# A change to a kernel

A Trainium2 kernel in raw Bass. Each change is traced through the code before it is run; then its result is given, and at the end why.

## The inputs

From the reference program:

~~~python
D_MODEL = 1024
BATCH = 1
SEQ = 256
DEPTH = 1
MEM_LEN = 256
HD = 64
SB_HEADS = 8
FOX_HEADS = 8
MEM_HEADS = 4
MEM_HD = 128
D_SB = SB_HEADS * HD
D_FOX = FOX_HEADS * HD
D_MEM = MEM_HEADS * MEM_HD
N_BRANCH = 3
D_FF = 4 * D_MODEL
BLOCK_Q = 128
EPS = 1e-6
NEG_INF = -1e30
SPLITS = (D_SB, D_SB, D_SB, D_FOX, D_FOX, D_FOX, FOX_HEADS, D_MEM, N_BRANCH * D_MODEL)
D_IN = sum(SPLITS)
DEPTH_2 = 2
N_A_LAYERS = DEPTH_2 // 2
N_B_LAYERS = DEPTH_2 - N_A_LAYERS
Q_BLOCK = 128
NEG_INF_2 = -1e30
NORM_EPS = 1e-6
NSA_HEADS = 16
NSA_GROUPS = 4
NSA_HPG = NSA_HEADS // NSA_GROUPS
NSA_DH = 64
CMP_BLOCK = 32
CMP_STRIDE = 16
CMP_HIDDEN = 256
SLC_BLOCK = 64
SLC_TOP = 16
WINDOW = 512
FORCE_SCORE = 1e4
NSA_IN_WIDTH = NSA_HEADS * NSA_DH + 6 * NSA_GROUPS * NSA_DH + 3 * NSA_HEADS
MLA_HEADS = 8
QK_NOPE = 128
QK_ROPE = 64
MLA_V = 128
Q_LORA = 384
KV_LORA = 256
ROPE_THETA = 10000.0
FFN_HIDDEN = -(-8 * D_MODEL // (3 * 256)) * 256
_drawn_inputs = setup_inputs
def setup_inputs(seed=0):
    out = dict(first_inputs(seed))
    for name, value in second_inputs(seed + 1).items():
        if name != "x":
            out[name + "_2"] = value
    return out
def setup_inputs(seed=0):
    import zlib
    import numpy as np
    out = dict(_drawn_inputs(seed))
    spreads = {}
    factors = {'g_mix_norm': 4.832,
     'g_mem_norm': 8.0,
     'g_fox_q': 8.0,
     'g_fox_k': 8.0,
     'g_mem_q': 8.0,
     'g_mem_k': 8.0,
     'g_mlp_norm': 2.959,
     'a_attn_norm_2': 7.691,
     'a_q_norm_2': 8.0,
     'a_kcmp_norm_2': 8.0,
     'a_kslc_norm_2': 8.0,
     'a_kwin_norm_2': 8.0,
     'a_cmp_pos_k_2': 8.0,
     'a_cmp_pos_v_2': 8.0,
     'a_cmp_k_b1_2': 8.0,
     'a_cmp_v_b1_2': 38.463,
     'kv_norm_2': 8.0,
     'kv_c_norm_2': 8.0,
     'kv_k_norm_2': 8.0,
     'b_attn_norm_2': 8.0,
     'b_q_a_norm_2': 8.0,
     'b_q_norm_2': 8.0,
     'ffn_norm_2': 4.067}
    for name, (base, spread) in spreads.items():
        noise = np.random.default_rng([zlib.crc32(name.encode()), seed]).standard_normal(out[name].shape)
        drawn = base * np.exp(spread * noise) if base else spread * noise
        out[name] = jnp.asarray(drawn.astype(out[name].dtype))
    for name, factor in factors.items():
        out[name] = (out[name] * factor).astype(out[name].dtype)
    return out
~~~

## The kernel

This version passes the check below. Parts that the changes do not touch are left out, as marked.

~~~python
from contextlib import ExitStack
from itertools import zip_longest
import numpy as np
import concourse.bass as bass
from concourse import mybir
F32 = mybir.dt.float32
F32R = mybir.dt.float32r
BF16 = mybir.dt.bfloat16
ALU = mybir.AluOpType
ACT = mybir.ActivationFunctionType
AX = mybir.AxisListType.X
EPS = 1e-6
NEG = -1e30
T = 256
D = 1024
CH = 2048
R_RAW, R_CUT = 3, 3
# ... lines 18 to 29 left out
def ins(name, *a, **k):
    return lambda e: OPS[name](e, *a, **k)
# ... lines 32 to 44 left out
def plan():
    out, off = [], 0
    for name, kt, widths in GEMMS:
        mine = []
        for b, w in enumerate(widths):
            per = 8 if w <= 256 else 4
# ... lines 51 to 58 left out
def columns():
    at, n = {}, 0
    for name, w in [
# ... lines 62 to 68 stand in the diff
        n += w
    return at, n
# ... lines 71 to 77 stand in the diff
    streams = {n: [] for n in names}
    count = {n: 0 for n in names}
    seen = {n: {} for n in names}
    sems = {n: ctx.enter_context(nc.semaphore("s_" + n)) for n in names}
    def sem(name):
        sems[name] = ctx.enter_context(nc.semaphore("s_" + name))
        return name
    def emit(eng, fn, waits, inc=True):
        for tok in waits:
# ... lines 87 to 89 left out
            if seen[eng].get(s, 0) < v:
                seen[eng][s] = v
                streams[eng].append(lambda e, s=s, v=v: e.wait_ge(sems[s], v))
        if inc:
            count[eng] += 1
            streams[eng].append(lambda e: fn(e).then_inc(sems[eng], 1))
# ... lines 96 to 98 left out
    def pe(fn, *waits, inc=True):
        return emit("pe", fn, waits, inc)
    def act(fn, *waits):
        return emit("act", fn, waits)
    def dve(fn, *waits):
        return emit("dve", fn, waits)
    def pool(fn, *waits):
        return emit("pool", fn, waits)
    def dma(eng, s, out, in_, *waits):
        count[s] = count.get(s, 0) + 16
        emit(eng, lambda e: e.dma_start(out, in_).then_inc(sems[s], 16), waits, inc=False)
        return (s, count[s])
    nt = [0]
    def sb(stack, shape, dt=F32):
        nt[0] += 1
        return stack.enter_context(nc.sbuf_tensor(f"t{nt[0]}", shape, dt))
    def copy(out, in_, *waits, scale=1.0):
        return act(ins("activation", out, in_, ACT.Copy, scale=scale), *waits)
    def tt(out, a, b, op, *waits, on=None):
        return (on or dve)(ins("tensor_tensor", out, a, b, op), *waits)
    def bc(ap, n):
        return ap.unsqueeze(2).to_broadcast([ap.shape[0], ap.shape[1], n])
    def bm(ap, n):
        return ap.unsqueeze(1).to_broadcast([ap.shape[0], n, ap.shape[1]])
    bank = [ctx.enter_context(nc.psum_tensor(f"ps{i}", [128, 512], F32)) for i in range(8)]
    raw = sb(ctx, [128, R_RAW, CH])
    whi = sb(ctx, [128, R_CUT, CH], F32R)
    wlo = sb(ctx, [128, R_CUT, CH], F32R)
    X = sb(ctx, [128, 2, D])
    HT = (sb(ctx, [128, 8, T], F32R), sb(ctx, [128, 8, T], F32R))
    C = sb(ctx, [128, MASK0])
# ... lines 130 to 136 left out
    def cst(name, rows=128):
        a, w = COLS[name]
        return C[0:rows, a:a + w] if a < MASK0 else late[0][0:rows, a - LATE0:a - LATE0 + w]
    late = []
    ident = cst("ident")
    cmaskb, smaskb, cmpmb = maskb[:, 0:128], maskb[:, 128:256], maskb[:, 256:736]
    used = [0]
    def cols(n):
        used[0] += n
        assert used[0] <= 640, used
        return small[:, used[0] - n:used[0]]
    t_id = dma("sp", sem("d_i"), C[:, 0:128], c_d[:, 0:128])
    tx = {}
    for c in range(2):
        for h in range(2):
            cs = slice(c * 512, (c + 1) * 512)
            tx[h, c] = dma("sp", sem(f"d_x{h}{c}"), X[:, h, cs], x_d[0, h * 128:(h + 1) * 128, cs])
    sem("d_m")
    sem("d_g0"), sem("d_g1")
    for i in range(R_RAW):
        sem(f"d_w{i}")
    g_tok = {}
    def gain_load(i, *waits):
        if i <= G_FF1:
            g_tok[i] = dma("pool", f"d_g{i % 2}", gB[:, i % 2, :], g_d[i:i + 1, :].to_broadcast([128, D]), *waits)
    gain_load(0)
    t_half = pool(ins("memset", half_[:], -0.5))
    t_idb = dve(ins("tensor_copy", identb[:], ident), t_id)
    raw_free = [[] for _ in range(R_RAW)]
# ... lines 166 to 171 stand in the diff
            i = st["load"]
            name, b, k, n, w, off = chunks[i]
            src = w_d[off:off + 128 * n * w].rearrange("(p c) -> p c", p=128)
            loaded[i] = dma("sp", f"d_w{i % R_RAW}", raw[:, i % R_RAW, 0:n * w], src, *raw_free[i % R_RAW])
            raw_free[i % R_RAW] = None
            st["load"] += 1
    slot_of = {}
    def cut_next():
# ... lines 180 to 185 stand in the diff
            g = cst(weight_gain[name])
            for j in range(n):
# ... lines 188 to 195 left out
        cutdone[i] = [t1, t2]
# ... lines 197 to 205 left out
    post = []
    def run_post():
        old = post[:]
        post.clear()
        for f in old:
            f()
    bank_free = [[] for _ in range(8)]
    g_turn = [0]
    pending = []
    def put_off(f, n=1, at=None):
        pending.insert(len(pending) if at is None else at, (n, f))
# ... lines 217 to 240 left out
    def gemm(name, A, ready, evac, pairs=((0, 1), (2, 3)), only=None):
# ... lines 242 to 272 left out
    def gemm_t(name, A, ready, evac, only=None):
# ... lines 274 to 311 left out
        _, _, _, n, w, _ = chunks[i]
        s = slot_of[i]
        k0 = tbank()
# ... lines 315 to 322 left out
        cut_free[s] = [t]
        t = copy(tmp, o, t)
        bank_free[k0] = [t]
# ... lines 326 to 331 left out
        for _ in zip_longest(product(name, *a, only=(0,)), product(name, *a, only=(1,))):
# ... lines 333 to 336 left out
        for _ in g:
# ... lines 338 to 342 left out
    def transposes(srcs, waits):
        k = tbank()
        for j, s in enumerate(srcs):
            n = s.shape[1]
            rows = s.shape[0]
            t = pe(ins("transpose", bank[k][0:n, j * 128:j * 128 + rows], s, ident[0:rows, 0:rows]),
                   t_id, *waits, *bank_free[k], inc=j == len(srcs) - 1)
        return k, t
    def tsplit(src, kt, h, dst, k0, *waits, key=None):
        hi, lo = dst
        toks = {}
        for b in range(0, kt, 4):
            n = min(4, kt - b)
            k, t = transposes([src[:, (b + j) * 128:(b + j + 1) * 128] for j in range(n)], waits)
# ... lines 357 to 365 left out
    def rstd(ss, n, a, b, *waits, on=None):
        t = (on or dve)(ins("tensor_scalar", ss, ss, a, b, ALU.mult, ALU.add), *waits)
# ... lines 368 to 372 left out
    def square_sum(src, ss, *waits):
        t = act(ins("activation", sqx[:, 0:src.shape[1]], src, ACT.Square, accum_out=ss), *waits, *sqx_free)
        sqx_free[:] = [t]
        return t
    def row_rstd(p, toks, r=None):
# ... lines 378 to 380 left out
    def stage(src, h, c, gi, dst, toks, *waits):
        cs = slice(c * 512, (c + 1) * 512)
        if gi is None:
            put_off(lambda: toks.update(tsplit(src[:, h, cs], 4, h, dst, 4 * c, *waits)))
            return
        t = tt(tmpa[:, h, cs], src[:, h, cs], gB[:, gi % 2, cs], ALU.mult, g_tok[gi], *waits, *tmp_free[h, c])
        def later():
            toks.update(tsplit(tmpa[:, h, cs], 4, h, dst, 4 * c, t))
            tmp_free[h, c] = [pe_now()]
        put_off(later)
        return t
# ... lines 392 to 411 stand in the diff
            rdy = u["ready"]()
            if u["mask"] is not None:
                m, c0 = u["mask"]
                w = m.shape[1]
# ... lines 416 to 425 stand in the diff
            mx = u["max"]
            t1 = dve(ins("tensor_reduce", mx, v, AX, ALU.max, negate=True), t)
            sc = [1.0] * nh
            if "scale" in u:
                t1 = tt(mx, mx, u["scale"][0], ALU.mult, t1, u["scale"][1])
# ... lines 431 to 442 stand in the diff
                    srcs.append(P[i % np_][:, a * nk + c:a * nk + min(c + 128, nk)])
            k, t = transposes(srcs, [info[i]])
            p_free[i % np_] = [t]
            rows = srcs[0].shape[1]
# ... lines 447 to 451 left out
            bank_free[k] = [t]
# ... lines 453 to 479 stand in the diff
    sbq, sbk = sb(L0, [128, 4, T]), sb(L0, [128, 4, T])
    sbv = sb(L0, [128, 2, 512])
    fxq_, fxk_ = sb(L0, [128, 8, T]), sb(L0, [128, 8, T])
    fxq, fxk = fxq_[0:66, :, :], fxk_[0:66, :, :]
# ... lines 484 to 486 left out
    mqT, mkT = sb(L0, [128, 4, T]), sb(L0, [128, 4, T])
    mv = sb(L0, [128, 2, 512])
    o_sb = (sb(L0, [128, 4, T], F32R), sb(L0, [128, 4, T], F32R))
    M0 = ExitStack()
    stg = sb(M0, [128, 2, 528])
# ... lines 492 to 496 left out
    tc_ = dma("pool", sem("d_c"), C[:, 128:MASK0], c_d[:, 128:MASK0], loaded[1])
    gain_load(1)
    tm = dma("pool", "d_m", memx[:], mem_d.rearrange("o (h p) d -> p (o h) d", p=128))
    t_mask = dma("pool", sem("d_k"), mask_stage, c_d[:, MASK0:LATE0])
# ... lines 501 to 516 left out
    stg_free = [[], []]
# ... lines 518 to 525 left out
        rel = []
        post.append(lambda: rel.append(tt(out, v, bc(ss, hd), ALU.mult, t, *free)))
        return rel
    def pairs_T(src, n, h, dst, tok, scale=None, d0=0):
        k, t = transposes([src[:, j * 128:(j + 1) * 128] for j in range(n)], [tok])
        p = bank[k][:, 0:n * 128].rearrange("p (k t) -> p k t", t=128)
        t1 = copy(dst[:, d0:d0 + n, h * 128:(h + 1) * 128], p, t, scale=1.0 if scale is None else scale)
        bank_free[k] = [t1]
        return t1, t
    def aug_T(src, n, h, dst, tok, g, d0=0):
        out = []
        for b in range(0, n, 4):
            m = min(4, n - b)
            k, t = transposes([src[:, b + j, :] for j in range(m)], tok)
            p = bank[k][0:66, 0:m * 128].rearrange("p (k t) -> p k t", t=128)
            t1 = copy(dst[:, d0 + b:d0 + b + m, h * 128:(h + 1) * 128], p, t, scale=g)
            bank_free[k] = [t1]
            out.append(t1)
        return out, t
    def ev_sbqk(b, h, ps, t):
        src = (fxv, stg)[b]
        t1 = copy(src[:, h, 0:512], ps, t, tok0["r"], scale=r0[:, h:h + 1])
# ... lines 548 to 566 left out
        t1 = act(ins("activation", na, z, ACT.Abs), t0)
        t1 = act(ins("activation", e_, na, ACT.Exp, scale=-1.0), t1)
        t1 = act(ins("activation", l, e_, ACT.Ln, bias=1.0), t1)
        t1 = dve(ins("scalar_tensor_tensor", out=f, in0=z, scalar=0.0, in1=l, op0=ALU.min, op1=ALU.subtract), t1)
# ... lines 571 to 582 left out
        bank_free[k] = [tF]
# ... lines 584 to 594 left out
        a, bb = (1.0, 64 * EPS) if b == 0 else (1.0 / 64, EPS)
        rel = head_norm(ps, 8, 64, a, bb, v[:, :, 0:64], (r0[:, h:h + 1], tok0["r"]), t, *stg_free[h])
        fcol, ocol = (64, 65) if b == 0 else (65, 64)
        src = FT[:, h, 40:48] if b == 0 else FT[:, h, 48:56]
        t1 = pool(ins("tensor_copy", v[:, :, fcol], src), tok0["F"], *stg_free[h])
        t2 = pool(ins("memset", v[:, :, ocol], 1.0), *stg_free[h])
# ... lines 601 to 606 left out
    def g_T(src, n, h, dst, tok, g, d0=0):
        k, t = transposes([src[:, j * 128:(j + 1) * 128] for j in range(n)], [tok])
        p = bank[k][:, 0:n * 128].rearrange("p (k t) -> p k t", t=128)
        t1 = copy(dst[:, d0:d0 + n, h * 128:(h + 1) * 128], p, t, scale=g)
        bank_free[k] = [t1]
# ... lines 612 to 614 left out
        rel = head_norm(ps, 4, 128, 1.0, 128 * EPS, v, (r0[:, h:h + 1], tok0["r"]), t, *stg_free[h])
# ... lines 616 to 625 left out
        rel = head_norm(ps, 4, 128, 1.0 / 128, EPS, v, (rm[:, h:h + 1], t_rm), t, *stg_free[h])
# ... lines 627 to 682 left out
        for _ in g:
# ... lines 684 to 691 left out
        t1 = act(ins("activation", o, ps, ACT.Tanh, scale=rh[:, h:h + 1]), t, tok0["rh"], t_mem_used)
# ... lines 693 to 695 left out
    def tick():
        step()
        next(gate_gen, None)
    o_fx = (sb(L0, [128, 4, T], F32R), sb(L0, [128, 4, T], F32R))
    o_tok = tmpa[:, :, 0:512]
    sb_view = [[x[:, 2 * j:2 * j + 2, :].rearrange("p a t -> p (a t)") for j in range(2)] for x in (sbq, sbk)]
    def finish_into(dst, h, nh, dv, sums, done):
        def f(ob, t):
            r = cols(nh)
            t1 = dve(ins("reciprocal", r, sums), t)
            t2 = tt(dst.rearrange("p (n d) -> p n d", d=dv), ob[:, 0:nh * dv].rearrange("p (n d) -> p n d", d=dv),
                    bc(r, dv), ALU.mult, t1, *o_free[h])
            done(h, t2)
            return [t2]
        return f
    sb_used = pe_now()
    o_free = [[sb_used], [sb_used]]
    units = []
    def done_branch(i):
        def f(h, t):
            def later():
                t_oT[i].update(tsplit(o_tok[:, h, :], 4, h, o_fx if i == 1 else HT, 0, t))
                o_free[h] = tmp_free[h, 0] = tmp_free[h, 1] = [pe_now()]
            if i == 1:
                put_off(later, 2)
            else:
                after_gates.append(later)
        return f
    after_gates = []
    for h in range(2):
# ... lines 726 to 751 stand in the diff
        put_off(f)
# ... lines 753 to 765 left out
        t1 = tt(mtmp[:, h, :], ps, g, ALU.mult, t, tg, t_attn_used, *mt_free[h])
        t2 = t_mg[h, nb] = tt(o, o, mtmp[:, h, :], ALU.add, t1, t_mg[h, nb], on=pool if b % 3 == 1 else dve)
# ... lines 768 to 774 left out
    def residual(name, A, ready, nxt=(), scale=None):
        p, tq, toks = [cols(2), cols(2)], [], [{} for _ in nxt]
        last = [None]
        def ev_res(b, h, ps, t):
# ... lines 779 to 785 left out
            if not nxt:
                t_out.append(dma("sp", sem(f"d_o{h}{b}"), out_d[0, h * 128:(h + 1) * 128, cs], o, t1))
# ... lines 788 to 799 left out
    tc_ = dma("pool", sem("d_l"), late[0][:], c_d[:, LATE0:], nx[1][1])
    def ffn(up, down, kt, swiglu, nx, nxt):
        t_h, (r, t_r) = nx
# ... lines 803 to 852 left out
        F.close()
# ... lines 854 to 878 stand in the diff
    def dup_T(i, h, t1, t2):
        k, tp = transposes([dup[:, i, h, g, :, :].rearrange("p a d -> p (a d)") for g in range(4)], [t1, t2])
        p = bank[k][:, :].rearrange("p (g t) -> p g t", t=128)
        t3 = copy(KD[i][0:64, :, h * 128:(h + 1) * 128], p[0:64], tp)
        if h == 0:
            t4 = dve(ins("tensor_copy", KD[i][64:128, :, 0:127], p[64:128, :, 1:128]), tp)
        else:
# ... lines 886 to 901 stand in the diff
            rel = []
            for i in range(2):
                src = ps[:, i * 256:(i + 1) * 256].rearrange("p (g d) -> p g d", d=64)
                t1 = copy(dup[:, i, h, :, 0, :], src, t, t_r, scale=r[:, h:h + 1])
                t2 = pool(ins("tensor_copy", dup[:, i, h, :, 1, :], dup[:, i, h, :, 0, :]), t1)
                put_off(lambda i=i, t1=t1, t2=t2: dup_T(i, h, t1, t2), 2)
# ... lines 908 to 921 stand in the diff
    def ev_ngate(h, ps, t):
        o = ng[:, h, :]
        t1 = act(ins("activation", o, ps, ACT.Tanh, scale=rh[:, h:h + 1]), t, t_rh)
        t2 = dve(ins("tensor_scalar", o, o, 0.5, 0.5, ALU.mult, ALU.add), t1)
# ... lines 926 to 933 left out
    t_blk = []
    for i, pos in enumerate(("posk", "posv")):
        for g in range(4):
# ... lines 937 to 965 stand in the diff
        t = tt(y, x, x, ALU.mult, t)
# ... lines 967 to 969 left out
        def rest():
            t1 = dve(ins("tensor_scalar", y, y, 0.5, 0.5, ALU.mult, ALU.add), t)
            t1 = tt(y, x, y, ALU.mult, t1)
            def later():
                k, tp = transposes([y[:, 0:128], y[:, 128:256]], [t1])
# ... lines 975 to 982 left out
    def compressed(i):
        w2 = cst("w2k" if i == 0 else "w2v")
        ob = tbank()
# ... lines 986 to 994 left out
        t1 = act(ins("activation", sqx[0:60, 0:64], o, ACT.Square, accum_out=ss), t, *sqx_free)
        sqx_free[:] = [t1]
# ... lines 997 to 1007 stand in the diff
    put_off(lambda: compressed(1), at=1)
# ... lines 1009 to 1012 left out
    units = []
# ... lines 1014 to 1016 left out
    ORDER = (1, 2, 0)
    def fin_nsa(br, h, hg, sums):
        def f(ob, t):
            f8 = cols(8)
            g = ng[:, h, :].rearrange("p (n c) -> p n c", c=3)[:, hg * 8:(hg + 1) * 8, br]
            t1 = dve(ins("reciprocal", f8, sums), t)
            t1 = tt(f8, f8, g, ALU.mult, t1, tn["g", h])
            dst = ot[:, h, hg * 512:(hg + 1) * 512]
            o3 = ob[:, :].rearrange("p (n d) -> p n d", d=64)
            if br == ORDER[0]:
                t_ot[h, hg] = tt(dst.rearrange("p (n d) -> p n d", d=64), o3, bc(f8, 64), ALU.mult, t1)
                return [t_ot[h, hg]]
            tmp = ob_tmp[:, hg, :]
            t2 = tt(tmp.rearrange("p (n d) -> p n d", d=64), o3, bc(f8, 64), ALU.mult, t1, *ob_free[hg])
            t3 = t_ot[h, hg] = tt(dst, dst, tmp, ALU.add, t2, t_ot[h, hg], on=pool if br == ORDER[1] else dve)
            ob_free[hg] = [t3]
            if br == ORDER[2]:
                put_off(lambda: t_w.update(tsplit(dst, 4, h, *((o_lo, 0) if hg == 0 else (HT, 4)), t3, key=4 * hg)), 2)
            return [t2]
# ... lines 1036 to 1071 stand in the diff
    A = ExitStack()
    kpe = sb(A, [128, 2, 64])
    vv = sb(A, [128, 2, D])
    qn, kn = sb(A, [128, 8, T]), sb(A, [128, 8, T])
    low = (sb(A, [128, 5, T], F32R), sb(A, [128, 5, T], F32R))
    b0 = COLS["b1k"][0] - LATE0
    tabs = late[0][:, b0:b0 + 512].rearrange("p (i h j d) -> p i h j d", i=2, h=2, j=4)
    stg = sb(A, [128, 2, D])
    rk = sb(A, [128, 2, 64])
    qr, kr = sb(A, [64, 8, T]), sb(A, [64, 8, T])
    qraw = sb(A, [128, 2, 1536])
    knr = sb(A, [128, 2, D])
    t_h, (r, t_r) = nx
# ... lines 1085 to 1094 left out
    def rope(src, n, i, h, out, waits, on):
# ... lines 1096 to 1098 left out
        t = [tt(p[j], (x1, x2, x1, x2)[j], bm(tabs[:, i, h, j, :], n), ALU.mult, t_tab, *waits, *rt_free, *tmp_all(), on=on)
# ... lines 1100 to 1105 left out
    scl = {}
    ksum, qsum = cols(32), cols(32)
    def low_rank(k0, n, gcol, key):
        def f(b, h, ps, t):
            ss = cols(1)
            w = n * 128
            t1 = act(ins("activation", sqx[:, 0:w], ps[:, 0:w], ACT.Square, scale=r[:, h:h + 1], accum_out=ss), t, t_r,
                     *sqx_free)
            sqx_free[:] = [t1]
            if key == "c":
                ta["kc", h] = act(ins("activation", sqx[:, 256:320], ps[:, 256:320], ACT.Square, scale=r[:, h:h + 1],
                                      accum_out=ksum[:, h * 8:h * 8 + 1]), t, t_r, *sqx_free)
                sqx_free[:] = [ta["kc", h]]
                t1 = ta["kpe", h] = copy(kpe[:, h, :], ps[:, 256:320], t, t_r, scale=r[:, h:h + 1])
            c = tmpa[:, h, 512:512 + w] if key == "c" else tmpa[:, h, 0:w]
            t2 = tt(c, ps[:, 0:w], cst(gcol), ALU.mult, t1, tc_, *tmp_all())
            t3 = rstd(ss, 1, 1.0 / w, EPS, t1, on=pool)
            scl[key, h] = ss, tt(ss, ss, r[:, h:h + 1], ALU.mult, t3, on=pool)
            def later():
                ta.setdefault(key, {}).update(tsplit(c, n, h, low, k0, t2, key=0))
                tmp_free[h, key == "c"] = [pe_now()]
            put_off(later, 1 if key == "c" else 2)
            return [t1, t2]
# ... lines 1129 to 1148 left out
        kc, kn_ = ksum[:, h * 8:h * 8 + 1], ksum[:, 16 + h * 8:24 + h * 8]
# ... lines 1150 to 1153 left out
        t5 = tt(r3, rk[:, h, :].unsqueeze(1).to_broadcast([128, 8, 64]), bc(kn_, 64), ALU.mult, *ta["rk", h], t, *ro_free[h],
                *tmp_all(), on=pool)
# ... lines 1156 to 1167 left out
        dst = knr if b < 2 else vv
        s, t_s = scl["c", h]
        t1 = ta["kv", b, h] = copy(dst[:, h, (b % 2) * 512:(b % 2 + 1) * 512], ps, t, t_s, scale=s)
# ... lines 1171 to 1183 left out
        t1 = copy(o, ps, t, t_s, scale=s)
# ... lines 1185 to 1204 left out
    units = []
    t_w = {}
    om = stg
    def fin_mla(h, c, sums):
        def f(ob, t):
            f4 = cols(4)
            t1 = dve(ins("reciprocal", f4, sums), t)
            o = om[:, h, c * 512:(c + 1) * 512]
            t2 = tt(o.rearrange("p (n d) -> p n d", d=128), ob[:, :].rearrange("p (n d) -> p n d", d=128), bc(f4, 128),
                    ALU.mult, t1, *s_free[h])
            put_off(lambda: t_w.update(tsplit(o, 4, h, *((low, 0) if c == 0 else (HT, 4)), t2, key=4 * c)), 2)
            return [t2]
        return f
    def rdy_mla(h, c):
        return lambda: [*tq[h, c], *[t for a in range(h + 1) for t in tk[a, c]]]
    def vr_mla(h, c):
        return lambda: [ta["kv", 2 + c, a] for a in range(h + 1)]
    for c in range(2):
        for h in range(2):
# ... lines 1224 to 1241 stand in the diff
        for c in range(2):
            tmp_free[h, c] = [pe_now(), *rt_free]
# ... lines 1244 to 1246 left out
    for s, v in t_out:
        streams["sp"].append(lambda e, s=s, v=v: e.wait_ge(sems[s], v))
    with nc.Block() as block:
        @block.tensor
        def _(e):
# ... lines 1252 to 1254 left out
        def _(e):
# ... lines 1256 to 1275 left out
    br = [i["w_branch_sb"][0], i["w_branch_fox"][0], i["w_branch_mem"][0]]
# ... lines 1277 to 1296 left out
def constants(i):
    f = np.float32
    c = np.zeros((128, NCOL), f)
    def put(name, v):
        a, w = COLS[name]
        v = np.asarray(v, f)
        c[:v.shape[0], a:a + w] = v.reshape(v.shape[0], w)
# ... lines 1304 to 1312 left out
    j = np.arange(60) % 15
    own = (np.arange(60) // 15)[None, :] == np.arange(4)[:, None]
# ... lines 1315 to 1326 stand in the diff
    put("sin", np.sin(ang))
# ... lines 1328 to 1337 stand in the diff
    put_in("gqq", i["b_q_norm_2"][0, 0:128].reshape(128, 1))
    put_in("grk", np.broadcast_to(i["kv_k_norm_2"][128:192], (128, 64)))
# ... lines 1340 to 1347 left out
    put_in("w2v", i["a_cmp_v_w2_2"][0].reshape(2, 128, 64).transpose(1, 0, 2).reshape(128, 128))
    put_in("bf", np.broadcast_to(i["b_forget"][0], (128, 8)))
# ... lines 1350 to 1355 stand in the diff
    i = {n: np.asarray(v) for n, v in inputs.items()}
    chunks, total = plan()
# ... lines 1358 to 1365 left out
    for name, b, k, n, width, off in chunks:
        m = w[name][k * 128:(k + n) * 128, first[name, b]:first[name, b] + width]
        stream[off:off + 128 * n * width] = m.reshape(n, 128, width).transpose(1, 0, 2).ravel()
# ... lines 1369 to 1375 stand in the diff
    build(nc, *args, out)
    r = run_bass_kernel_spmd(nc, [{f"in_{n}": a for n, a in arrays.items()}], core_ids=[0])
    return r.results[0]["out_0"]
~~~

## The check

Each version is built for the chip and then run in the instruction-level simulator with its race detector on. The run must end, and the outputs must be finite and agree with the reference within bounds. A version can fail by a data race, a semaphore race, a deadlock, NaN or inf, wrong values, a read of memory that it has not written, or a refusal by the build. The simulator fills memory that was never written with NaN and refuses most reads of bytes that still belong to an earlier tile.

## Change 1, to the kernel above

~~~diff
--- before.py
+++ after.py
@@ -62,7 +62,7 @@
             ("ident", 128), ("negl", 128), ("negone", 128), ("upper", 128), ("one", 128), ("gfq", 1), ("gfk", 1),
             ("gmq", 1), ("gmk", 1), ("bf", 8),
             ("cmask", 128), ("smask", 128), ("cmpm", 480),
-            ("rowv", 2), ("qaug", 64), ("kaug", 4), ("caug", 2), ("cos", 64), ("sin", 64), ("gnq", 1), ("gnc", 1),
+            ("rowv", 2), ("cos", 64), ("sin", 64), ("gnq", 1), ("gnc", 1),
             ("gns", 1), ("gnw", 1), ("gkk", 1), ("gqq", 1), ("posk", 16), ("posv", 16), ("b1k", 256), ("b1v", 256), ("gkv", 8), ("gmla", 8),
             ("w2k", 128), ("w2v", 128), ("grk", 64), ("grq", 64), ("gkc", 256), ("gqa", 384)]:
         at[name] = (n, w)
@@ -71,7 +71,7 @@
 COLS, NCOL = columns()
 MASK0, LATE0 = COLS["cmask"][0], COLS["rowv"][0]
 G_MIX, G_MEM, G_MLP, G_NSA, G_FF0, G_FF1 = range(6)
-def build(nc, x_d, mem_d, w_d, c_d, g_d, out_d):
+def build(nc, x_d, mem_d, w_d, c_d, g_d, p_d, out_d):
     chunks, _ = plan()
     ctx = ExitStack()
     names = ["pe", "act", "dve", "pool", "sp"]
@@ -166,6 +166,7 @@
     cut_free = [[] for _ in range(R_CUT)]
     loaded, cutdone = {}, {}
     st = {"load": 0, "cut": 0}
+    plain = {"cmpk", "cmpv"}
     weight_gain = {"kva": "gkv", "qa": "gmla"}
     def fill():
         while st["load"] < len(chunks) and raw_free[st["load"] % R_RAW] is not None:
@@ -180,6 +181,8 @@
         i = st["cut"]
         name, b, k, n, w, off = chunks[i]
         st["cut"] += 1
+        if name in plain:
+            return
         s = slot_of[i] = i % R_CUT
         r, h, l = raw[:, i % R_RAW, 0:n * w], whi[:, s, 0:n * w], wlo[:, s, 0:n * w]
         if name in weight_gain:
@@ -392,20 +395,20 @@
     def pe_now():
         return ("pe", count["pe"])
     def attention(store, units, free, s_banks=(6, 7), o_banks=(2, 3), lag=1, tick=step):
-        run_post()
         P, PT = store
         np_, nt_, ns_ = len(P), len(PT), len(s_banks)
         p_free, pt_free = [free] * np_, [free] * nt_
         n = len(units)
         groups = []
         for u in units:
-            if u["group"] not in groups:
-                groups.append(u["group"])
+            for hd in u["heads"]:
+                if hd["group"] not in groups:
+                    groups.append(hd["group"])
         info = {}
         def stage_a(i):
             u = units[i]
             k = s_banks[i % ns_]
-            nk = u["heads"][0]["keys"]
+            nk = u["keys"]
             nh = len(u["heads"])
             v = bank[k][:, 0:nh * nk].rearrange("p (a k) -> p a k", k=nk)
             first = True
@@ -416,10 +419,12 @@
                 pe(ins("matmul", v[:, :, c0:c0 + w], identb[:], bm(m, nh), start=True, stop=False, skip_group_check=True),
                    t_idb, t_mask, *rdy, *bank_free[k], inc=False)
                 first = False
-            for a, hd in enumerate(u["heads"]):
-                o = bank[k][:, a * nk:(a + 1) * nk]
-                for z, (l, r) in enumerate(hd["products"]):
-                    end = z == len(hd["products"]) - 1 and a == nh - 1
+            for a, (c0, w, prods) in enumerate(u["products"]):
+                for z, (l, r) in enumerate(prods):
+                    o = bank[k][:, c0:c0 + w]
+                    if len(r.shape) == 3:
+                        o = o.rearrange("p (a k) -> p a k", a=r.shape[1])
+                    end = z == len(prods) - 1 and a == len(u["products"]) - 1
                     t = pe(ins("matmul", o, l, r, start=first, stop=end, skip_group_check=True),
                            *rdy, *bank_free[k], inc=end)
                     first = False
@@ -431,12 +436,12 @@
                 sc = [u["scale"][0][:, a:a + 1] for a in range(nh)]
             for a in range(nh):
                 t = act(ins("activation", P[i % np_][:, a * nk:(a + 1) * nk], bank[k][:, a * nk:(a + 1) * nk], ACT.Exp,
-                            bias=mx[:, a:a + 1], scale=sc[a], accum_out=u["sum"][:, a:a + 1]), t1, *p_free[i % np_])
+                            bias=mx[:, a:a + 1], scale=sc[a], accum_out=u["sum"][a]), t1, *p_free[i % np_])
             bank_free[k] = [t]
             info[i] = t
         def stage_b(i):
             u = units[i]
-            nk = u["heads"][0]["keys"]
+            nk = u["keys"]
             srcs = []
             for a in range(len(u["heads"])):
                 for c in range(0, nk, 128):
@@ -453,27 +458,34 @@
             info[i] = t
         def stage_c(i):
             u = units[i]
-            ob = o_banks[groups.index(u["group"]) % len(o_banks)]
             z = 0
             vrdy = u["vready"]()
             for hd in u["heads"]:
                 vs = hd["values"]
+                ob = o_banks[groups.index(hd["group"]) % len(o_banks)]
                 for c, (rows, v) in enumerate(vs):
-                    t = pe(ins("matmul", bank[ob][:, hd['o']:hd['o'] + v.shape[1]], PT[i % nt_][0:rows, z * 128:(z + 1) * 128], v, start=c == 0, stop=c == len(vs) - 1),
-                        info[i], *vrdy, *bank_free[ob],
-                        inc=hd is u["heads"][-1] and c == len(vs) - 1)
+                    t = pe(ins("matmul", bank[ob][:, hd['o']:hd['o'] + v.shape[1]],
+                               PT[i % nt_][0:rows, z * 128:(z + 1) * 128], v, start=c == 0, stop=c == len(vs) - 1),
+                           info[i], *vrdy, *bank_free[ob], inc=hd is u["heads"][-1] and c == len(vs) - 1)
                     z += 1
             pt_free[i % nt_] = [t]
-            if u["last"] is not None:
-                bank_free[ob] = u["last"](bank[ob], t)
+            for g, f in u["last"].items():
+                ob = o_banks[groups.index(g) % len(o_banks)]
+                bank_free[ob] = f(bank[ob], t)
         for i in range(n + lag + 1):
-            if i < n:
+            early = i < n and units[i].get("before") is not None
+            if early:
+                units[i]["before"]()
+            elif i < n:
                 stage_a(i)
             if 0 <= i - lag < n:
                 stage_b(i - lag)
             if 0 <= i - lag - 1 < n:
                 stage_c(i - lag - 1)
-            tick()
+            if early:
+                stage_a(i)
+            if i > 0:
+                tick()
         pending[:] = [(1, f) for _, f in pending]
     L0 = ExitStack()
     FT = sb(L0, [128, 2, 64])
@@ -726,26 +738,29 @@
         nkb, per = h + 1, 4 // (h + 1)
         sums = cols(8)
         for u0 in range(0, 8, per):
-            hs = []
+            hs, pr = [], []
             for n in range(u0, u0 + per):
-                hs.append(dict(products=[(fxq[:, n, h * 128:(h + 1) * 128], fxk[:, n, 0:128 * nkb])],
-                               keys=128 * nkb,
+                pr.append(((n - u0) * 128 * nkb, 128 * nkb, [(fxq[:, n, h * 128:(h + 1) * 128], fxk[:, n, 0:128 * nkb])]))
+                hs.append(dict(group=("fox", h),
                                values=[(128, fxv[:, b, n * 64:(n + 1) * 64]) for b in range(nkb)], o=n * 64))
-            units.append(dict(heads=hs, mask=(cmaskb, 128 * h), group=("fox", h), max=cols(per), sum=sums[:, u0:u0 + per],
+            units.append(dict(products=pr, heads=hs, keys=128 * nkb, mask=(cmaskb, 128 * h), max=cols(per),
+                              sum=[sums[:, n:n + 1] for n in range(u0, u0 + per)],
                               ready=lambda: [t for b in range(2) for g in range(2) for t in tok0["fx", b, g]],
                               vready=lambda: [tok0["fxv", 0], tok0["fxv", 1]],
-                              last=finish_into(o_tok[:, h, :], h, 8, 64, sums, done_branch(1))
-                              if u0 + per == 8 else None))
+                              last={("fox", h): finish_into(o_tok[:, h, :], h, 8, 64, sums, done_branch(1))}
+                              if u0 + per == 8 else {}))
     for h in range(2):
         sums = cols(4)
         for u0 in range(0, 4, 2):
-            hs = [dict(products=[(mqT[:, n, h * 128:(h + 1) * 128], mkT[:, n, :])], keys=256,
-                       values=[(128, mv[:, b, n * 128:(n + 1) * 128]) for b in range(2)], o=n * 128)
-                  for n in range(u0, u0 + 2)]
-            units.append(dict(heads=hs, mask=None, group=("mem", h), max=cols(2), sum=sums[:, u0:u0 + 2],
+            two = range(u0, u0 + 2)
+            pr = [((n - u0) * 256, 256, [(mqT[:, n, h * 128:(h + 1) * 128], mkT[:, n, :])]) for n in two]
+            hs = [dict(values=[(128, mv[:, b, n * 128:(n + 1) * 128]) for b in range(2)], o=n * 128, group=("mem", h))
+                  for n in two]
+            units.append(dict(products=pr, heads=hs, keys=256, mask=None, max=cols(2), sum=[sums[:, n:n + 1] for n in two],
                               ready=lambda: [tok0["mq", 0], tok0["mq", 1], tok0["mk", 0], tok0["mk", 1]],
                               vready=lambda: [tok0["mv", 0], tok0["mv", 1]],
-                              last=finish_into(o_tok[:, h, :], h, 4, 128, sums, done_branch(2)) if u0 == 2 else None))
+                              last={("mem", h): finish_into(o_tok[:, h, :], h, 4, 128, sums, done_branch(2))}
+                              if u0 == 2 else {}))
     attention(sb_view, units, [sb_used], tick=tick)
     run(gate_gen)
     for f in after_gates:
@@ -854,25 +869,27 @@
         return nx
     nx = ffn("up", "down", 32, False, nx, (G_NSA,))
     N = ExitStack()
-    nq = sb(N, [66, 16, T])
-    ks, kw = sb(N, [66, 4, T]), sb(N, [66, 4, T])
+    qA, qB = sb(N, [128, 8, T], F32R), sb(N, [72, 8, T], F32R)
+    kA, kB = sb(N, [128, 4, 2, T], F32R), sb(N, [72, 4, 2, T], F32R)
+    cA, cB = sb(N, [128, 60], F32R), sb(N, [72, 2, 60], F32R)
     vs_, vw = sb(N, [128, 2, 256]), sb(N, [128, 2, 256])
-    kcT = sb(N, [66, 60])
     vc = sb(N, [60, 64])
-    kst = sb(N, [60, 66])
+    kst = sb(N, [60, 128])
     ng = sb(N, [128, 2, 48])
-    stg = sb(N, [128, 2, 528])
+    stg = sb(N, [128, 2, 1024])
     hid = [sb(N, [128, 2, 60]) for _ in range(2)]
     N2 = ExitStack()
     KD = [sb(N2, [128, 4, T]) for _ in range(2)]
-    blk = sb(N2, [128, 16, 60])
-    blks = [(sb(N2, [128, 16, 60], F32R), sb(N2, [128, 16, 60], F32R)) for _ in range(2)]
+    blk = [sb(N2, [128, 16, 60]) for _ in range(2)]
     dup = sb(N2, [128, 2, 2, 4, 2, 64])
     gx, gy = sb(N2, [60, 2, 256]), sb(N2, [60, 2, 256])
     ngt = sb(N2, [48, T])
     t_h, (r, t_r) = nx
     rh = cols(2)
     t_rh = pool(ins("tensor_scalar", rh, r, 0.5, None, ALU.mult), t_r)
+    t_pos = [dma("pool", sem(f"d_p{i}"), dst[64:72].rearrange(f), p_d[:, a:b].bitcast(F32R), t_r)
+             for i, (dst, f, a, b) in enumerate(((qB, "p n t -> p (n t)", 0, 2048), (kB, "p g b t -> p (g b t)", 2048, 4096),
+                                                 (cB, "p g k -> p (g k)", 4096, 4216)))]
     tn = {}
     stg_free = [[], []]
     kd_tok = [[], []]
@@ -886,16 +903,32 @@
             t4 = dve(ins("tensor_copy", KD[i][64:128, :, 127:255], p[64:128, :, :]), tp)
         bank_free[k] = [t3, t4]
         kd_tok[i] += [t3, t4]
+    def stack_T(v, h, A, B, g, low, waits):
+        toks = []
+        for b in range(0, v.shape[1], 4):
+            k, t = transposes([v[:, b + j, :] for j in range(4)], waits)
+            p = bank[k][:, :].rearrange("p (n t) -> p n t", t=128)
+            a, bb = (x[:, b:b + 4, h * 128:(h + 1) * 128] for x in (A, B))
+            t1 = copy(a, p, t, tc_, scale=g)
+            t2 = pool(ins("tensor_copy", bb[0:64], a[0:64].bitcast(F32)), t1)
+            t3 = dve(ins("scalar_tensor_tensor", out=a[low], in0=p[low], scalar=g[low], in1=a[low].bitcast(F32),
+                         op0=ALU.mult, op1=ALU.subtract), t1, t2)
+            bank_free[k] = [t1, t3]
+            toks += [t2, t3]
+        return toks, t
+    LOW_Q, LOW_K = slice(64, 128), slice(0, 64)
     def ev_q(b, h, ps, t):
-        v = stg[:, h, :].rearrange("p (n d) -> p n d", d=66)
+        v = stg[:, h, :].rearrange("p (n d) -> p n d", d=128)
         rel = head_norm(ps, 8, 64, 1.0, 64 * EPS, v[:, :, 0:64], (r[:, h:h + 1], t_r), t, *stg_free[h])
-        a = h * 32 + b * 16
-        t1 = pool(ins("tensor_copy", v[:, :, 64:66], cst("qaug")[:, a:a + 16].rearrange('p (n c) -> p n c', c=2)),
-                  tc_, *stg_free[h])
+        both = []
+        post.append(lambda: both.append(pool(ins("tensor_copy", v[:, :, 64:128], v[:, :, 0:64]), *rel)))
         def later():
-            tn["q", b, h], tp = aug_T(v, 8, h, nq, [*rel, t1], cst("gnq", 66), d0=b * 8)
+            tn["q", b, h], tp = stack_T(v, h, qA, qB, cst("gnq"), LOW_Q, [*rel, *both])
             stg_free[h] = [tp]
-        put_off(later, 2)
+        if b == 0:
+            put_off(later, 2)
+        else:
+            tn["later", h] = later
         return rel
     def ev_nsa(b, h, ps, t):
         if b == 0:
@@ -908,14 +941,16 @@
                 rel = [t1]
             return rel
         else:
-            dst, dv, g = ((ks, vs_, "gns"), (kw, vw, "gnw"))[b - 1]
-            v = stg[:, h, 0:264].rearrange("p (n d) -> p n d", d=66)
+            br = b - 1
+            dv, g = ((vs_, "gns"), (vw, "gnw"))[br]
+            v = stg[:, h, 0:512].rearrange("p (n d) -> p n d", d=128)
             tn["v", b, h] = copy(dv[:, h, :], ps[:, 256:512], t, t_r, scale=r[:, h:h + 1])
             rel = head_norm(ps[:, 0:256], 4, 64, 1.0 / 64, EPS, v[:, :, 0:64], (r[:, h:h + 1], t_r), t, tn["v", b, h],
-                           *stg_free[h])
-            t1 = pool(ins("tensor_copy", v[:, :, 64:66], bm(cst("kaug")[:, h * 2:h * 2 + 2], 4)), tc_, *stg_free[h])
+                            *stg_free[h])
+            both = []
+            post.append(lambda: both.append(pool(ins("tensor_copy", v[:, :, 64:128], v[:, :, 0:64]), *rel)))
             def later():
-                tn["k", b, h], tp = aug_T(v, 4, h, dst, [*rel, t1], cst(g, 66))
+                tn["k", b, h], tp = stack_T(v, h, kA[:, :, br, :], kB[:, :, br, :], cst(g), LOW_K, [*rel, *both])
                 stg_free[h] = [tp]
             put_off(later, 2)
             return rel
@@ -937,29 +972,24 @@
             v = KD[i][:, g, :].rearrange("p (j k c) -> p j k c", k=8, c=2)
             for a in range(2):
                 src = v[:, a:a + 15, :, 0].rearrange("p j k -> p k j")
-                dst = blk[:, a * 8:(a + 1) * 8, g * 15:(g + 1) * 15]
+                dst = blk[i][:, a * 8:(a + 1) * 8, g * 15:(g + 1) * 15]
                 pos_ = cst(pos)[:, a * 8:(a + 1) * 8]
-                t = tt(dst, src, bc(pos_, 15), ALU.add, *kd_tok[i], tc_, *(t_blk[0] if i else []))
-        t1 = copy(blks[i][0][:], blk[:], t)
-        t_blk.append([t1, tt(blks[i][1][:], blk[:], blks[i][0][:].bitcast(F32), ALU.subtract, t1)])
+                t = tt(dst, src, bc(pos_, 15), ALU.add, *kd_tok[i], tc_)
+        t_blk.append(t)
     thin("ngate", op_h, t_h, ngt[:], ev_ngate)
     run(gemm("nsq0", op_h, t_h, lambda b, h, ps, t: ev_q(0, h, ps, t)))
     def mlp(i, name, b1):
         o = bank[6 + i][0:60, 0:256]
-        hi, lo = blks[i]
         for c in [c for c in range(len(chunks)) if chunks[c][0] == name]:
             assert used_chunks[0] == c
             used_chunks[0] += 1
             prepare(c)
-            s, k0 = slot_of[c], chunks[c][2]
+            k0 = chunks[c][2]
             for j in range(8):
-                k = k0 + j
-                wh, wl = whi[:, s, j * 256:(j + 1) * 256], wlo[:, s, j * 256:(j + 1) * 256]
-                pe(ins("matmul", o, hi[:, k, :], wh, start=k == 0, stop=False), *t_blk[i], *cutdone[c], *bank_free[6 + i],
-                   inc=False)
-                pe(ins("matmul", o, hi[:, k, :], wl, start=False, stop=False), inc=False)
-                t = pe(ins("matmul", o, lo[:, k, :], wh, start=False, stop=k == 15), inc=j == 7)
-            cut_free[s] = [t]
+                t = pe(ins("matmul", o, blk[i][:, k0 + j, :], raw[:, c % R_RAW, j * 256:(j + 1) * 256],
+                           start=k0 + j == 0, stop=k0 + j == 15), t_blk[i], loaded[c], *bank_free[6 + i], inc=j == 7)
+            raw_free[c % R_RAW] = [t]
+            fill()
         x, y = gx[:, i, :], gy[:, i, :]
         t = tt(x, o, cst(b1, 60), ALU.add, t, tc_)
         bank_free[6 + i] = [t]
@@ -997,11 +1027,18 @@
         t1 = rstd(ss, 1, 1.0 / 64, EPS, t1)
         t1 = dve(ins("tensor_scalar", kst[:, 0:64], o, ss, None, ALU.mult), t1)
         bank_free[ob] = [t1]
-        t2 = pool(ins("tensor_copy", kst[:, 64:66], cst('caug', 60)), tc_)
+        t2 = pool(ins("tensor_copy", kst[:, 64:128], kst[:, 0:64]), t1)
         def later():
             k, t3 = transposes([kst[:]], [t1, t2])
-            tn["kc"] = copy(kcT[:], bank[k][0:66, 0:60], t3, scale=cst("gnc", 66))
-            bank_free[k] = [tn["kc"]]
+            p = bank[k][:, 0:60]
+            t4 = copy(cA[:], p, t3, tc_, scale=cst("gnc"))
+            tn["kc"] = []
+            for g in range(2):
+                tn["kc"].append(pool(ins("tensor_copy", cB[0:64, g, :], cA[0:64].bitcast(F32)), t4))
+            t5 = dve(ins("scalar_tensor_tensor", out=cA[LOW_K], in0=p[LOW_K], scalar=cst("gnc")[LOW_K],
+                         in1=cA[LOW_K].bitcast(F32), op0=ALU.mult, op1=ALU.subtract), t4, *tn["kc"])
+            tn["kc"].append(t5)
+            bank_free[k] = [t4, t5]
         put_off(later, at=1)
     run(gemm("nsq1", op_h, t_h, lambda b, h, ps, t: ev_q(1, h, ps, t)))
     put_off(lambda: compressed(0), at=0)
@@ -1036,36 +1073,45 @@
         return f
     def rdy_nsa(br, h, hg):
         def f():
-            if br == 0:
-                return [*tn["q", hg, h], tn["kc"]]
-            return [*tn["q", hg, h], *[t for a in range(h + 1) for t in tn["k", br, a]]]
+            k = tn["kc"] if br == 0 else [t for a in range(h + 1) for b in (1, 2) for t in tn["k", b, a]]
+            return [*tn["q", hg, h], *k, *t_pos]
         return f
     def vr_nsa(br, h):
-        return lambda: [tn["vc"]] if br == 0 else [tn["v", br, a] for a in range(h + 1)]
+        return lambda: [tn["vc"]] if br == 0 else [tn["v", b, a] for b in (1, 2) for a in range(h + 1)]
+    def later_queries():
+        for h in range(2):
+            tn["later", h]()
     for hg in range(2):
         for h in range(2):
-            for br in ORDER:
-                sums = cols(8)
-                nkb = 1 if br == 0 else h + 1
-                per = 4 // nkb
-                for u0 in range(0, 8, per):
-                    hs = []
-                    for n in range(hg * 8 + u0, hg * 8 + u0 + per):
-                        q = nq[:, n, h * 128:(h + 1) * 128]
-                        g = n // 4
-                        o = (n % 8) * 64
-                        if br == 0:
-                            hs.append(dict(products=[(q, kcT[:])], keys=60, values=[(60, vc[:])], o=o))
-                        else:
-                            kk, vv = ((ks, vs_), (kw, vw))[br - 1]
-                            hs.append(dict(products=[(q, kk[:, g, 0:128 * nkb])], keys=128 * nkb,
-                                           values=[(128, vv[:, b, g * 64:(g + 1) * 64]) for b in range(nkb)], o=o))
-                    mask = (cmpmb[:, (h * 4 + g) * 60:(h * 4 + g + 1) * 60], 0) if br == 0 else (cmaskb, 128 * h)
-                    units.append(dict(heads=hs, mask=mask, group=("nsa", h, br, hg), max=cols(per),
-                                      sum=sums[:, u0:u0 + per], ready=rdy_nsa(br, h, hg), vready=vr_nsa(br, h),
-                                      last=fin_nsa(br, h, hg, sums) if u0 + per == 8 else None))
+            sums = [cols(8) for _ in range(3)]
+            nkb = h + 1
+            hs_ = slice(h * 128, (h + 1) * 128)
+            per = 2 // nkb
+            for u0 in range(0, 8, per):
+                ns = range(u0, u0 + per)
+                w = 256 * nkb
+                pr, hs = [], []
+                for n in ns:
+                    g = (hg * 8 + n) // 4
+                    ks_ = slice(0, 128 * nkb)
+                    pr.append(((n - u0) * w, w, [(qA[:, n, hs_], kA[:, g, :, ks_]), (qB[:, n, hs_], kB[:, g, :, ks_])]))
+                    for br, dv in ((1, vs_), (2, vw)):
+                        hs.append(dict(values=[(128, dv[:, b, g * 64:(g + 1) * 64]) for b in range(nkb)], o=n * 64,
+                                       group=(hg, h, br)))
+                units.append(dict(products=pr, heads=hs, keys=128 * nkb, mask=(cmaskb, 128 * h), max=cols(len(hs)),
+                                  sum=[sums[br][:, n:n + 1] for n in ns for br in (1, 2)], ready=rdy_nsa(1, h, hg),
+                                  vready=vr_nsa(1, h), before=later_queries if (hg, h, u0) == (1, 0, 0) else None,
+                                  last={(hg, h, br): fin_nsa(br, h, hg, sums[br]) for br in (1, 2)} if u0 + per == 8 else {}))
+            for u0 in range(0, 8, 4):
+                ns = range(u0, u0 + 4)
+                pr = [((n - u0) * 60, 60, [(qA[:, n, hs_], cA[:]), (qB[:, n, hs_], cB[:, hg, :])]) for n in ns]
+                hs = [dict(values=[(60, vc[:])], o=n * 64, group=(hg, h, 0)) for n in ns]
+                g = h * 4 + hg * 2 + u0 // 4
+                units.append(dict(products=pr, heads=hs, keys=60, mask=(cmpmb[:, g * 60:(g + 1) * 60], 0), max=cols(4),
+                                  sum=[sums[0][:, n:n + 1] for n in ns], ready=rdy_nsa(0, h, hg), vready=vr_nsa(0, h),
+                                  last={(hg, h, 0): fin_nsa(0, h, hg, sums[0])} if u0 == 4 else {}))
     attention([[sb(N, [128, 512]) for _ in range(3)], [sb(N, [128, 512]) for _ in range(2)]], units, [],
-              s_banks=(6, 7, 0), lag=2)
+              s_banks=(6, 7, 0), o_banks=(2, 3, 1), lag=2)
     nx = residual("nwo", parts(o_lo, range(4)) + parts(HT, range(4, 8)), t_w, (G_FF0,))
     N.close()
     nx = ffn("gu0", "dn0", 22, True, nx, (None,))
@@ -1224,18 +1270,18 @@
             nkb, per = h + 1, 4 // (h + 1)
             sums = cols(4)
             for u0 in range(0, 4, per):
-                hs = []
-                for n in range(c * 4 + u0, c * 4 + u0 + per):
-                    hs.append(dict(products=[(qn[:, n, h * 128:(h + 1) * 128], kn[:, n, 0:128 * nkb]),
-                                             (qr[:, n, h * 128:(h + 1) * 128], kr[:, n, 0:128 * nkb])],
-                                   keys=128 * nkb,
-                                   values=[(128, vv[:, b, n * 128:(n + 1) * 128]) for b in range(nkb)],
-                                   o=(n % 4) * 128))
-                n0 = c * 4 + u0
-                units.append(dict(heads=hs, mask=(cmaskb, 128 * h), group=("mla", h, c), max=cols(per),
-                                  scale=(scl["q", h][0][:, n0:n0 + per], scl["q", h][1]),
-                                  sum=sums[:, u0:u0 + per], ready=rdy_mla(h, c), vready=vr_mla(h, c),
-                                  last=fin_mla(h, c, sums) if u0 + per == 4 else None))
+                hs, pr = [], []
+                ns = range(c * 4 + u0, c * 4 + u0 + per)
+                for n in ns:
+                    pr.append(((n - ns[0]) * 128 * nkb, 128 * nkb,
+                               [(qn[:, n, h * 128:(h + 1) * 128], kn[:, n, 0:128 * nkb]),
+                                (qr[:, n, h * 128:(h + 1) * 128], kr[:, n, 0:128 * nkb])]))
+                    hs.append(dict(values=[(128, vv[:, b, n * 128:(n + 1) * 128]) for b in range(nkb)],
+                                   o=(n % 4) * 128, group=("mla", h, c)))
+                units.append(dict(products=pr, heads=hs, keys=128 * nkb, mask=(cmaskb, 128 * h), max=cols(per),
+                                  scale=(scl["q", h][0][:, ns[0]:ns[0] + per], scl["q", h][1]),
+                                  sum=[sums[:, n % 4:n % 4 + 1] for n in ns], ready=rdy_mla(h, c), vready=vr_mla(h, c),
+                                  last={("mla", h, c): fin_mla(h, c, sums)} if u0 + per == 4 else {}))
     attention([[knr[:, 0, 0:512], knr[:, 0, 512:1024], knr[:, 1, 0:512]], [qraw[:, 0, 0:512], qraw[:, 1, 0:512]]],
               units, [], s_banks=(6, 7, 0), lag=2)
     for h in range(2):
@@ -1315,12 +1361,6 @@
     ok = own[None, None] & (16 * j[None, None, None, :] + 31 <= t[:, :, None, None])
     put("cmpm", np.where(ok, 0.0, NEG).reshape(128, 480))
     put("rowv", t >= 31)
-    sl = (f(2.0) ** (f(-8.0) * np.arange(1, 17, dtype=f) / f(16))).astype(f)
-    q = np.stack([np.broadcast_to(-sl * t[:, :, None].astype(f), (128, 2, 16)),
-                  np.broadcast_to(sl, (128, 2, 16))], -1)
-    put("qaug", q)
-    put("kaug", np.stack([np.ones((128, 2)), t], -1))
-    put("caug", np.stack([np.ones(60), 16 * j + 15.5], -1))
     inv = (f(10000.0) ** (-np.arange(0, 64, 2, dtype=f) / f(64))).astype(f)
     ang = t[:, :, None].astype(f) * inv
     put("cos", np.cos(ang))
@@ -1328,10 +1368,11 @@
     def put_in(name, v):
         a, w = COLS[name]
         c[:v.shape[0], a:a + w] = v
-    for name, key in (("gfq", "g_fox_q"), ("gfk", "g_fox_k"), ("gnq", "a_q_norm_2"), ("gnc", "a_kcmp_norm_2"),
-                      ("gns", "a_kslc_norm_2"), ("gnw", "a_kwin_norm_2")):
+    for name, key in (("gfq", "g_fox_q"), ("gfk", "g_fox_k")):
         put_in(name, i[key].reshape(64, 1))
         c[64:66, COLS[name][0]] = 1.0
+    for name, key in (("gnq", "a_q_norm_2"), ("gnc", "a_kcmp_norm_2"), ("gns", "a_kslc_norm_2"), ("gnw", "a_kwin_norm_2")):
+        put_in(name, np.concatenate([i[key].reshape(64, 1)] * 2))
     put_in("gmq", i["g_mem_q"].reshape(128, 1))
     put_in("gmk", i["g_mem_k"].reshape(128, 1))
     put_in("gkk", i["kv_k_norm_2"][0:128].reshape(128, 1))
@@ -1350,6 +1391,27 @@
     put_in("gkc", np.broadcast_to(i["kv_c_norm_2"], (128, 256)))
     put_in("gqa", np.broadcast_to(i["b_q_a_norm_2"][0], (128, 384)))
     return c
+def position_rows():
+    f = np.float32
+    def high(x):
+        return ((x.view(np.uint32) + 0x800) & np.uint32(0xFFFFF000)).view(f)
+    sl = (f(2.0) ** (f(-8.0) * np.arange(1, 17, dtype=f) / f(16))).astype(f)
+    t = np.arange(T, dtype=f)
+    q = np.zeros((2, 4, 8, T), f)
+    q[:, 0] = (-sl[:, None] * t).reshape(2, 8, T)
+    q[:, 2] = np.broadcast_to(sl[:, None], (16, T)).reshape(2, 8, T)
+    for a in (0, 2):
+        x = q[:, a].copy()
+        q[:, a] = high(x)
+        q[:, a + 1] = x - q[:, a]
+    k = np.zeros((2, 4, 4, 2, T), f)
+    c = np.zeros((2, 4, 2, 60), f)
+    for hg in range(2):
+        k[hg, 0:2, 2 * hg:2 * hg + 2] = 1.0
+        k[hg, 2:4, 2 * hg:2 * hg + 2] = t
+        c[hg, 0:2, hg] = 1.0
+        c[hg, 2:4, hg] = 16 * (np.arange(60) % 15) + 15.5
+    return np.concatenate([x.reshape(8, -1) for x in (q, k, c)], 1)
 def kernel(**inputs):
     import concourse.bacc as bacc
     from concourse.bass_utils import run_bass_kernel_spmd
@@ -1369,7 +1431,7 @@
     gains = np.stack([i["g_mix_norm"][0], i["g_mem_norm"][0], i["g_mlp_norm"][0], i["a_attn_norm_2"][0],
                       i["ffn_norm_2"][0], i["ffn_norm_2"][1]])
     arrays = {"x": np.ascontiguousarray(i["x"]), "mem": np.ascontiguousarray(i["mem"]), "w": stream,
-              "c": constants(i), "g": gains}
+              "c": constants(i), "g": gains, "p": position_rows()}
     nc = bacc.Bacc("TRN2", target_bir_lowering=False, num_devices=1)
     args = [nc.dram_tensor(f"in_{n}", a.shape, F32, kind="ExternalInput").ap() for n, a in arrays.items()]
     out = nc.dram_tensor("out_0", (1, T, D), F32, kind="ExternalOutput").ap()
~~~

### Trace

1. Hunks in order.
 - `columns()`: drops `qaug`, `kaug`, `caug` (70 columns) after `LATE0`.
 - `build(..., p_d, out_d)`: new DRAM input.
 - `plain`, `cut_next`: chunks of `cmpk`/`cmpv` are no longer cut; `raw` slots.
 - `attention`: `run_post()` removed, groups per head, products per column range, `sum` a list, `last` a dict, `before` hook, tick only for `i > 0`.
 - fox and mem units: new format.
 - N tiles: `qA,qB,kA,kB,cA,cB`, wider `stg`/`kst`, two fp32 `blk`; three pool DMAs on `d_p0..2`.
 - `stack_T`, `ev_q`, `ev_nsa`, `mlp`, `compressed`.
 - NSA units; o_banks (2,3,1); MLA units; host constants, `position_rows`, `"p"`.

2. Host arrays. `q` is (2,4,8,256) → 8×2048, `k` is (2,4,4,2,256) → 8×2048, `c` is (2,4,2,60) → 8×120. The sum is 4216, matching bounds 0, 2048, 4096, 4216. Destinations `qB[64:72]` (8×256), `kB[64:72]` (4×2×256) and `cB[64:72]` (2×60) agree. Dict order x, mem, w, c, g, p agrees with the signature. The dropped constants have no printed reader left; the others are found by name. `gnq`, `gnc`, `gns`, `gnw` now fill 128 rows.

3. Position arithmetic. Rows 0,1 hold the high and low part of -sl·t against 1; rows 2,3 hold sl high and low against t. `qB` holds both halves' rows (hg 0 in 64..67, hg 1 in 68..71). Can head n of hg 0 pick up hg 1's slope? `k[hg, ..., 2*hg:2*hg+2]` is nonzero only for that half's groups, and `c[hg, ..., hg]` likewise, so the foreign rows multiply zero. t ≤ 255 and 239.5 are short mantissas.

4. Split product. `copy` writes the rounded value to all 128 rows of `a`. For q, rows 0:64 stay high and rows 64:128 become p·g − high. For k, `t2` first saves high into `bb[0:64]`, then `t3`, waiting on `t1, t2`, turns rows 0:64 into the low part. Then A·A = qh·kl + ql·kh and B·B = qh·kh + position. Only low×low is missing, about 2^-24 relative. The same holds for `cA`, `cB`: `t5` waits for both pool copies through `*tn["kc"]`.

5. Operand rules. `scalar_tensor_tensor` reads one PSUM tensor, one SBUF tensor and an SBUF scalar at the same start partition as the SBUF tensor (64 or 0). The Pool copies touch only SBUF. The DMAs into F32R are on `pool`; the Trainium skill's DMA page says a float32r destination always casts and that casting belongs to GpSimd, so the issuing queue is right. Partitions 64:72 are disjoint from the Pool writes to 0:64.

6. Does the DMA overwrite memory of a closed ffn tile? It waits on `t_r`, the row statistic of the completed residual. Its body is partly left out, but the statistic covers both halves of X, hence the last down matmuls; TensorE completes in program order by the skill. Readers wait through `*t_pos` in `rdy_nsa`.

7. Raw weights. For `cmpk`, n·w = 8·256 = 2048 = CH. `mlp` reads fp32 `blk[i]` [128,60] and fp32 `raw` [128,256], waits `loaded[c]` and `t_blk[i]`, starts at k=0, stops at k=15. Then `raw_free[c % R_RAW] = [t]; fill()` restores the chain. Could a look-ahead cut find `loaded[c+L]` missing? Three cut slots bound L to 2; chunk c+2 needs slot c−1, already freed by its own cut or by `mlp`. `prepare` itself is left out. No printed line of `mlp` reads `slot_of` or `cutdone` any longer.

8. Score banks. h=0: per=2, w=256, four heads, nk=128, 512 columns. `kA[:, g, :, 0:128]` is [128,2,128]; output viewed with a=2, so the order is n, then branch, equal to the heads and to the `sum` list. h=1: per=1, w=512, two heads, nk=256. Compressed: 4×60=240 columns. The mask matmul starts the bank; columns it does not cover have clear bits and are overwritten by the first product, then accumulated by the second, as the skill's PSUM page describes. `end` falls on the last product.

9. Value banks. Groups per (hg,h) appear as 1, 2, 0, giving banks 2, 3, 1. Each head's value group finishes before the next `start` in its bank. `last` runs branch 1 then 2, so `t_ot` exists before the addition; branch 0 follows. `bank_free[ob]` guards reuse. PT chunks: 4×1, 2×2 or 4×1, matching `z`. The compressed mask index h·4+hg·2+u0//4 equals the old h·4+g.

10. Overwriting q. `qA` holds eight heads, refilled at unit (1,0,0). `later_queries` transposes on TensorE after every `stage_a` of hg 0 was emitted; `t1` waits for the transpose, hence for those matmuls. `t2` and `t3` follow. `stage_a(i)` then runs last in that iteration, so `tn["q", 1, h]` exists. `stg` has no later writer within N.

11. Removed `run_post()`. `rel` and `both` are filled by posted functions, in order. Gemm bank releases may be these same lists. Could a bank be reused while its list is empty? Bank 0 is first used by `stage_a(2)`, banks 2 and 3 not before `stage_c(0)` at i=3 (i=2 in the fox call); one tick at i=1 precedes each. Whether `step` or the end of `gemm` calls `run_post` is in left-out lines, so this stays open. If neither did, `both` would be empty at `later_queries`.

12. The skipped tick. `tn["kc"]` is first read at `stage_a(4)`: h=0 has four local units first. Ticks at i=1,2,3 remain, three instead of four. With one entry per step, the queue runs `compressed(0)`, `compressed(1)`, then the `later` placed `at=1`: the third tick sets `tn["kc"]`. Exactly enough on that reading; the q entries of nsq1 no longer sit in the queue.

13. Space and columns. Changed N plus N2 tiles were 16384+8192+240+264+4224+3840+15360 = 48504 bytes and are now 4·8192+240+480+512+8192+7680 = 49872. After N2 closes, N is 12.9 KB larger. A alone lists about 81 KB, while N with its attention tiles comes near 79 KB if the unseen `ot`, `ob_tmp` and `o_lo` have their natural shapes. No overflow is indicated. `cols` in NSA: 24+24 per (hg,h), as before, plus the same `f8`; 640 is not disturbed.

14. Other units. Fox and mem offsets are (n−u0)·128·nkb and (n−u0)·256. MLA uses `ns[0]`, and `sums[:, n % 4]` is right for c=0 and 1. `two`, `ns` and `pr` are used eagerly, so no late binding alters them.

15. Weighing. No certain fault is met. The riskiest new access is the refill of `qA`/`qB`, closed by the transposes queued behind all hg 0 matmuls with `t1` waiting on them. The residual risk is the dropped `run_post()` with the skipped first tick, and the look-ahead in `prepare`. The forecast is a pass.

Verdict before the run: it passes the check (chance of passing: 72 in 100).

### Result

The version passed the check.

## Why change 1 passed

A near version failed with a data race:

~~~text
RaceCondition: Single-core race (core 0)
READ(t35) without proper synchronization with prior op WRITE(t35) that updates s_d_l to 16, but this READ only waited on s_d_l >= 0. The prior op is SDMA packets on SWDGE queue 0 (qPoolDynamic) engines 0,1,2,3,4,5,6,7,8,9,10,11,12,13,14,15 (#8 on engine 0).
Prior Instruction I-10366 :  PL DMACopy wait:S[s_pool]>=59 out=[dt.float32@t35_set:[[1720, 128], [1, 1720]]] in=[dt.float32@in_c_set+1388:[[3108, 128], [1, 1720]]] queue=qPoolDynamic mode=Copy oob_is_err=True cce_op=AluOpType.bypass single_packet=False ant_dge_precooked=False  update:S[s_d_l]+=16
[cut]
~~~

From that version to this one:

~~~diff
--- before.py
+++ after.py
@@ -910,5 +910,5 @@
             p = bank[k][:, :].rearrange("p (n t) -> p n t", t=128)
             a, bb = (x[:, b:b + 4, h * 128:(h + 1) * 128] for x in (A, B))
-            t1 = copy(a, p, t, scale=g)
+            t1 = copy(a, p, t, tc_, scale=g)
             t2 = pool(ins("tensor_copy", bb[0:64], a[0:64].bitcast(F32)), t1)
             t3 = dve(ins("scalar_tensor_tensor", out=a[low], in0=p[low], scalar=g[low], in1=a[low].bitcast(F32),
@@ -1032,5 +1032,5 @@
             k, t3 = transposes([kst[:]], [t1, t2])
             p = bank[k][:, 0:60]
-            t4 = copy(cA[:], p, t3, scale=cst("gnc"))
+            t4 = copy(cA[:], p, t3, tc_, scale=cst("gnc"))
             tn["kc"] = []
             for g in range(2):
~~~

The place most likely to break is the ScalarE read of the gain column. `cst("gnq")`, `cst("gns")`, `cst("gnw")` and `cst("gnc")` lie in `late[0]`, filled by `tc_ = dma("pool", sem("d_l"), late[0][:], ...)`.

Before the change, the Pool copies of `qaug`, `kaug` and `caug` waited on `tc_`. The transposes waited on those copies and the scaled `copy` on the transposes, so the order arrived indirectly. The new duplicate copies wait only on `*rel` or `t1`, and that chain is gone. In `compressed` an order behind the DMA still seems to arrive by a longer way, since its input comes from `mlp`, where `t = tt(x, o, cst(b1, 60), ALU.add, t, tc_)` waits on the token.

`t1 = copy(a, p, t, tc_, scale=g)` restores the order in `stack_T`, and `t4 = copy(cA[:], p, t3, tc_, scale=cst("gnc"))` states it directly in `compressed`. The later `scalar_tensor_tensor` reads of the same gains wait on `t1` or `t4`. When `stack_T` runs, `tc_` is the `d_l` token.

The near version lacks both waits. Its message names the 1720-column DMA I-10366 into t35, started from in_c+1388 (1388 + 1720 = 3108), and a read that waited only for `s_d_l >= 0`. The reader is not named; it is likely the `copy` in `stack_T`.

The rule comes from the message and the Trainium skill's DMA page: only the full semaphore increment says the data has landed. The Pool copies follow the DMA on its issuing queue, but that does not order its completion.

The trace in hindsight. The forecast was right, but the access that decides the case was not examined. Steps 4 and 5 followed `t1`, `t3` and the legality of the gain scalar, yet never asked which wait orders that scalar behind the `d_l` DMA. Step 15 ranked the `qA`/`qB` refill as riskiest, and the `tc_` wait is never mentioned. Step 13's 48504 and 49872 bytes, its figure of about 81 KB (80896 bytes) and step 12's three ticks recount correctly.

Step 6 (ffn body), step 7 (`prepare`), step 11 (who calls `run_post`), step 12 (entries per step) and step 13 (unseen tiles) rested on left-out lines. The pass settles these for the checker: bank lists, `both` and `tn["kc"]` were filled in time, the look-ahead held and the space sufficed. On a chip: not run.

To carry over. When a change removes a copy whose wait on a constants DMA also ordered later readers through a chain, list every remaining read of that constant tile, scale operands included. Check that each still reaches the DMA's token directly or through its producers.
